# A change to a kernel

A Trainium2 kernel in Tile. Each change is traced through the code before it is run; then its result is given, and at the end why.

## The reference

~~~python
import numpy as np
def setup_inputs():
    B, H, S = (2, 8, 2112)
    max_rel = 16
    return {'logits': np.random.randn(B, H, S, S).astype(np.float32), 'rel_bias': np.random.randn(H, 2 * max_rel + 1).astype(np.float32)}
def reference(logits, rel_bias):
    B, H, S, _ = logits.shape
    max_rel = 16
    pos = np.arange(S)
    rel = pos[:, None] - pos[None, :]
    rel_clipped = np.clip(rel, -max_rel, max_rel) + max_rel
    bias = rel_bias[:, rel_clipped].copy()
    logits = logits + bias[None, :, :, :]
    logits = logits - logits.max(axis=-1, keepdims=True)
    exp = np.exp(logits)
    return (exp / exp.sum(axis=-1, keepdims=True)).astype(np.float32)
import numpy as _np_drawn
_drawn = setup_inputs
def setup_inputs():
    _np_drawn.random.seed(92544728)
    return _drawn()
~~~

## The kernel

This version passes the check below.

~~~python
from contextlib import ExitStack
import concourse.bass as bass
import concourse.tile as tile
from concourse import bass_utils, mybir
from concourse._compat import with_exitstack
FP32 = mybir.dt.float32
I32 = mybir.dt.int32
EXP = mybir.ActivationFunctionType.Exp
ALU = mybir.AluOpType
ENG = mybir.EngineType
@with_exitstack
def kernel_body(
    ctx: ExitStack,
    tc: tile.TileContext,
    logits: bass.AP,
    rel_bias: bass.AP,
    out: bass.AP,
):
    nc = tc.nc
    P = 128
    B, H, S, S2 = logits.shape
    assert S == S2
    MR = 16
    W = 2 * MR + 1
    ROWS = B * H * S // P
    PB = S // ROWS
    assert ROWS * P == B * H * S and PB * ROWS == S and PB == H == 8
    R = 6
    NBUF = 4
    STEP = R * NBUF
    N = ROWS // R
    HALF = R // 2
    assert ROWS % STEP == 0
    MW = S + ROWS - 1
    FW = S + STEP - 1
    BIG = 3.0e38
    io = ctx.enter_context(tc.tile_pool(name="io", bufs=1))
    X = [io.tile([P, R * S], FP32, tag=f"X{b}", name=f"X{b}") for b in range(NBUF)]
    F = io.tile([P, FW], FP32, tag="F", name="F")
    rbS = io.tile([P, W], FP32, tag="rbS", name="rbS")
    nmax = io.tile([P, STEP], FP32, tag="nmax", name="nmax")
    tot = io.tile([P, STEP], FP32, tag="tot", name="tot")
    rec = io.tile([P, STEP], FP32, tag="rec", name="rec")
    ip = io.tile([P, 3, PB], I32, tag="ip", name="ip")
    ps = ctx.enter_context(tc.tile_pool(name="ps", bufs=1, space=bass.MemoryType.PSUM))
    M = ps.tile([P, 4096], FP32, tag="M", name="M")
    def view(t, offset, dims):
        return bass.AP(tensor=t.tensor, offset=t.offset + offset, ap=[[list(t.ap[0])[0], P]] + dims)
    def rows(t, j, n):
        return bass.AP(tensor=t.tensor, offset=t.offset + j * S, ap=[[ROWS * S, P], [1, n * S]])
    with tc.tile_critical(no_gpsimd_drain=True):
        ld = [nc.alloc_semaphore(f"ld{b}") for b in range(NBUF)]
        st = [nc.alloc_semaphore(f"st{b}") for b in range(NBUF)]
        added = nc.alloc_semaphore("added")
        expd = nc.alloc_semaphore("expd")
        scaled = nc.alloc_semaphore("scaled")
        inv = nc.alloc_semaphore("inv")
        rb = nc.alloc_semaphore("rb")
        pre = nc.alloc_semaphore("pre")
        idx = nc.alloc_semaphore("idx")
        dve = nc.alloc_semaphore("dve")
        def take(eng, sem, n):
            eng.wait_ge(sem, n).then_inc(sem, -n)
        def load(j, b):
            nc.sync.dma_start(out=X[b][:, :], in_=rows(logits, j, R)).then_inc(ld[b], 16)
        def store(j, b, s0=0, n=R):
            take(nc.sync, scaled, n)
            nc.sync.dma_start(
                out=rows(out, j + s0, n), in_=X[b][:, s0 * S : (s0 + n) * S]
            ).then_inc(st[b], 16)
        for r in range(R):
            nc.sync.dma_start(
                out=X[0][:, r * S : (r + 1) * S], in_=rows(logits, r, 1)
            ).then_inc(ld[0] if r == R - 1 else pre, 16)
        for n in range(1, NBUF):
            load(n * R, n)
        rbB = view(F, 0, [[1, H * W]])
        nc.scalar.dma_start(
            out=rbB,
            in_=bass.AP(tensor=rel_bias.tensor, offset=rel_bias.offset, ap=[[0, P], [1, H * W]]),
        ).then_inc(rb, 16)
        nc.gpsimd.iota(ip[:, 0], pattern=[[0, PB]], base=0, channel_multiplier=1).then_inc(idx, 1)
        nc.gpsimd.iota(ip[:, 2], pattern=[[1, PB]], base=0, channel_multiplier=0).then_inc(idx, 1)
        v = nc.vector
        done = [0]
        def then(ins):
            done[0] += 1
            ins.then_inc(dve, 1)
        def settle():
            v.wait_ge(dve, done[0])
        SC = H * W
        mask = [F[:, SC + i * PB : SC + (i + 1) * PB] for i in range(9)]
        dp, dh, eq, hm, gt, le, lt, ra, rz = mask
        v.wait_ge(idx, 2)
        then(v.tensor_scalar(out=ip[:, 1], in0=ip[:, 0], scalar1=3, scalar2=7,
                             op0=ALU.logical_shift_right, op1=ALU.bitwise_and))
        settle()
        then(v.tensor_tensor(out=dh, in0=ip[:, 1], in1=ip[:, 2], op=ALU.subtract))
        then(v.tensor_scalar(out=ip[:, 0], in0=ip[:, 0], scalar1=7, scalar2=None, op0=ALU.bitwise_and))
        settle()
        then(v.tensor_tensor(out=dp, in0=ip[:, 0], in1=ip[:, 2], op=ALU.subtract))
        then(v.tensor_scalar(out=hm, in0=dh, scalar1=0.0, scalar2=None, op0=ALU.is_equal))
        settle()
        for m, op in ((eq, ALU.is_equal), (gt, ALU.is_gt), (le, ALU.is_le), (lt, ALU.is_lt)):
            then(v.tensor_scalar(out=m, in0=dp, scalar1=0.0, scalar2=None, op0=op))
        v.wait_ge(rb, 16)
        settle()
        then(v.tensor_tensor(
            out=view(F, 0, [[W, H], [1, W]]), in0=view(F, 0, [[W, H], [1, W]]),
            in1=view(F, SC + 3 * PB, [[1, H], [0, W]]), op=ALU.mult))
        settle()
        then(v.tensor_reduce(out=rbS[:, :], in_=view(F, 0, [[1, W], [W, H]]),
                             axis=mybir.AxisListType.X, op=ALU.add))
        settle()
        low, high = rbS[:, W - 1 : W], rbS[:, 0:1]
        then(v.tensor_scalar(out=ra, in0=gt, scalar1=low, scalar2=None, op0=ALU.mult))
        then(v.tensor_scalar(out=rz, in0=gt, scalar1=low, scalar2=None, op0=ALU.mult))
        then(v.tensor_tensor(
            out=view(F, 0, [[W, PB], [1, W]]), in0=view(F, SC + 2 * PB, [[1, PB], [0, W]]),
            in1=view(rbS, W - 1, [[0, PB], [-1, W]]), op=ALU.mult))
        settle()
        then(v.scalar_tensor_tensor(out=ra, in0=le, scalar=high, in1=ra, op0=ALU.mult, op1=ALU.add))
        then(v.scalar_tensor_tensor(out=rz, in0=lt, scalar=high, in1=rz, op0=ALU.mult, op1=ALU.add))
        settle()
        U = ROWS - 1 - MR
        then(v.tensor_tensor(
            out=view(M, U, [[ROWS, PB], [1, W]]), in0=view(F, 0, [[W, PB], [1, W]]),
            in1=view(F, SC + 8 * PB, [[1, PB], [0, W]]), op=ALU.add))
        then(v.tensor_copy(out=view(M, U + W, [[ROWS, PB], [1, ROWS - W]]),
                           in_=view(F, SC + 7 * PB, [[1, PB], [0, ROWS - W]])))
        then(v.tensor_copy(out=M[:, 0:U], in_=low.to_broadcast([P, U])))
        then(v.tensor_copy(out=M[:, U + PB * ROWS : MW], in_=high.to_broadcast([P, MW - U - PB * ROWS])))
        settle()
        def strip(j):
            v.tensor_copy(out=F[:, :], in_=M[:, bass.ds(ROWS - STEP - j, FW)]).then_inc(dve, 1)
        def add(b):
            take(v, ld[b], 16)
            for r in range(b * R, (b + 1) * R):
                x = X[b][:, (r - b * R) * S : (r - b * R + 1) * S]
                v.tensor_tensor_reduce(
                    out=x, in0=x, in1=F[:, STEP - 1 - r : STEP - 1 - r + S], scale=-1.0, scalar=BIG,
                    op0=ALU.add, op1=ALU.min, accum_out=nmax[:, r : r + 1],
                ).then_inc(added, 1)
        def exps(b):
            for r in range(b * R, (b + 1) * R):
                x = X[b][:, (r - b * R) * S : (r - b * R + 1) * S]
                take(nc.scalar, added, 1)
                nc.scalar.activation(
                    out=x, in_=x, func=EXP, scale=-1.0, bias=nmax[:, r : r + 1],
                    accum_out=tot[:, r : r + 1],
                ).then_inc(expd, 1)
        def scale(b):
            for r0 in range(b * R, (b + 1) * R, HALF):
                take(v, expd, HALF)
                v.reciprocal(out=rec[:, r0 : r0 + HALF], in_=tot[:, r0 : r0 + HALF]).then_inc(inv, 1)
                take(v, inv, 1)
                for r in range(r0, r0 + HALF):
                    x = X[b][:, (r - b * R) * S : (r - b * R + 1) * S]
                    v.tensor_scalar_mul(out=x, in0=x, scalar1=rec[:, r : r + 1]).then_inc(scaled, 1)
        v.sem_inc(dve, -done[0])
        take(v, pre, 16 * (R - 1))
        with nc.Fori(0, ROWS - STEP + 1, STEP, engines=[ENG.DVE]) as j:
            strip(j)
            take(v, dve, 1)
            for b in range(NBUF):
                add(b)
                scale(b)
        with nc.Fori(0, ROWS // STEP, 1, engines=[ENG.Activation]):
            for b in range(NBUF):
                exps(b)
        store(0, 0)
        with nc.Fori(0, ROWS - 2 * STEP + 1, STEP, engines=[ENG.SP]) as j:
            for b in range(NBUF):
                store(j + (b + 1) * R, (b + 1) % NBUF)
                take(nc.sync, st[b], 16)
                load(j + (b + NBUF) * R, b)
        for n in range(N - NBUF + 1, N - 1):
            store(n * R, n % NBUF)
        store((N - 1) * R, (N - 1) % NBUF, 0, HALF)
        store((N - 1) * R, (N - 1) % NBUF, HALF, R - HALF)
        for b in range(NBUF):
            take(nc.sync, st[b], 32 if b == (N - 1) % NBUF else 16)
_INS = ['logits', 'rel_bias']
_OUTS = [((2, 8, 2112, 2112), 'float32')]
def kernel(**inputs):
    import numpy as _np
    import concourse.bacc as _bacc
    import concourse.tile as _tile
    from concourse import mybir as _mybir
    from concourse.bass_utils import run_bass_kernel_spmd as _run
    nc = _bacc.Bacc("TRN2", target_bir_lowering=False, num_devices=1)
    arrays, args = {}, []
    for name in _INS:
        a = _np.ascontiguousarray(inputs[name])
        if a.dtype.kind in "iu":
            a = a.astype(_np.int64)
        arrays[f"in_{name}_dram"] = a
        args.append(nc.dram_tensor(f"in_{name}_dram", a.shape, _mybir.dt.from_np(a.dtype), kind="ExternalInput").ap())
    for i, (shape, dtype) in enumerate(_OUTS):
        dt = _mybir.dt.from_np(_np.dtype(dtype))
        args.append(nc.dram_tensor(f"out_{i}_dram", shape, dt, kind="ExternalOutput").ap())
    with _tile.TileContext(nc) as tc:
        kernel_body(tc, *args)
    r = _run(nc, [arrays], core_ids=[0])
    got = tuple(r.results[0][f"out_{i}_dram"] for i in range(len(_OUTS)))
    return got[0]
~~~

## The check

Each version is built for the chip and then run in the instruction-level simulator with its race detector on. The run must end, and the outputs must be finite and agree with the reference within bounds. A version can fail by a data race, a semaphore race, a deadlock, NaN or inf, wrong values, a read of memory that it has not written, or a refusal by the build. The simulator fills memory that was never written with NaN and refuses most reads of bytes that still belong to an earlier tile. Tile gives a tile its slot at its first write; tiles of one tag take their slots in the order in which the code first writes them, while other ready work may be reordered; a deadlock over slots is found when the kernel is built.

## Change 1, to the kernel above

~~~diff
--- before.py
+++ after.py
@@ -56,7 +56,6 @@
         scaled = nc.alloc_semaphore("scaled")
         inv = nc.alloc_semaphore("inv")
         rb = nc.alloc_semaphore("rb")
-        pre = nc.alloc_semaphore("pre")
         idx = nc.alloc_semaphore("idx")
         dve = nc.alloc_semaphore("dve")
         def take(eng, sem, n):
@@ -68,17 +67,14 @@
             nc.sync.dma_start(
                 out=rows(out, j + s0, n), in_=X[b][:, s0 * S : (s0 + n) * S]
             ).then_inc(st[b], 16)
-        for r in range(R):
-            nc.sync.dma_start(
-                out=X[0][:, r * S : (r + 1) * S], in_=rows(logits, r, 1)
-            ).then_inc(ld[0] if r == R - 1 else pre, 16)
-        for n in range(1, NBUF):
+        nc.scalar.dma_start(
+            out=bass.AP(tensor=F.tensor, offset=F.offset, ap=[[PB * list(F.ap[0])[0], P // PB], [1, H * W]]),
+            in_=bass.AP(
+                tensor=rel_bias.tensor, offset=rel_bias.offset, ap=[[0, P // PB], [1, H * W]]
+            ),
+        ).then_inc(rb, 16)
+        for n in range(NBUF):
             load(n * R, n)
-        rbB = view(F, 0, [[1, H * W]])
-        nc.scalar.dma_start(
-            out=rbB,
-            in_=bass.AP(tensor=rel_bias.tensor, offset=rel_bias.offset, ap=[[0, P], [1, H * W]]),
-        ).then_inc(rb, 16)
         nc.gpsimd.iota(ip[:, 0], pattern=[[0, PB]], base=0, channel_multiplier=1).then_inc(idx, 1)
         nc.gpsimd.iota(ip[:, 2], pattern=[[1, PB]], base=0, channel_multiplier=0).then_inc(idx, 1)
         v = nc.vector
@@ -91,6 +87,9 @@
         SC = H * W
         mask = [F[:, SC + i * PB : SC + (i + 1) * PB] for i in range(9)]
         dp, dh, eq, hm, gt, le, lt, ra, rz = mask
+        Q = 32
+        RB, RT, RC, RW = [SC + 9 * PB + 2 * Q * i for i in range(4)]
+        then(v.memset(F[:, RB : RB + 2 * Q], 0.0))
         v.wait_ge(idx, 2)
         then(v.tensor_scalar(out=ip[:, 1], in0=ip[:, 0], scalar1=3, scalar2=7,
                              op0=ALU.logical_shift_right, op1=ALU.bitwise_and))
@@ -109,8 +108,17 @@
             out=view(F, 0, [[W, H], [1, W]]), in0=view(F, 0, [[W, H], [1, W]]),
             in1=view(F, SC + 3 * PB, [[1, H], [0, W]]), op=ALU.mult))
         settle()
-        then(v.tensor_reduce(out=rbS[:, :], in_=view(F, 0, [[1, W], [W, H]]),
+        then(v.tensor_reduce(out=F[:, RB : RB + W], in_=view(F, 0, [[1, W], [W, H]]),
                              axis=mybir.AxisListType.X, op=ALU.add))
+        settle()
+        then(v.transpose(out=F[:, RT : RT + 2 * Q], in_=F[:, RB : RB + 2 * Q]))
+        settle()
+        then(v.tensor_copy(out=view(F, RC, [[Q, 2], [PB, Q // PB], [1, PB]]),
+                           in_=view(F, RT, [[Q, 2], [PB, Q // PB], [0, PB]])))
+        settle()
+        then(v.transpose(out=F[:, RW : RW + 2 * Q], in_=F[:, RC : RC + 2 * Q]))
+        settle()
+        then(v.tensor_copy(out=rbS[:, :], in_=F[:, RW : RW + W]))
         settle()
         low, high = rbS[:, W - 1 : W], rbS[:, 0:1]
         then(v.tensor_scalar(out=ra, in0=gt, scalar1=low, scalar2=None, op0=ALU.mult))
@@ -158,7 +166,6 @@
                     x = X[b][:, (r - b * R) * S : (r - b * R + 1) * S]
                     v.tensor_scalar_mul(out=x, in0=x, scalar1=rec[:, r : r + 1]).then_inc(scaled, 1)
         v.sem_inc(dve, -done[0])
-        take(v, pre, 16 * (R - 1))
         with nc.Fori(0, ROWS - STEP + 1, STEP, engines=[ENG.DVE]) as j:
             strip(j)
             take(v, dve, 1)
~~~

### Trace

1. The diff, hunk by hunk.
 - Hunk 1 deletes the semaphore `pre`.
 - Hunk 2 deletes the six one-row loads of `X[0]` and makes `load(n * R, n)` cover n = 0..3. The rel_bias DMA moves ahead of them, and its destination in `F` now has leading dimension `[PB * step, P // PB]`. Its increment is still `rb` by 16.
 - Hunk 3 adds `Q`, the column offsets `RB, RT, RC, RW` in `F`, and a memset of `F[:, RB : RB + 2 * Q]`.
 - Hunk 4 sends the `tensor_reduce` to `F[:, RB : RB + W]` instead of `rbS`, then adds transpose, copy, transpose and a copy into `rbS`.
 - Hunk 5 deletes `take(v, pre, 16 * (R - 1))`.

2. Constants. ROWS = 2·8·2112/128 = 264, PB = 2112/264 = 8, W = 33, H·W = 264, so SC = 264. STEP = 24 and FW = 2112 + 23 = 2135. The masks take columns 264 to 335. RB = 336, RT = 400, RC = 464, RW = 528, and the last column used is 591. That is below 2135, so every new slice lies inside `F`, and the four areas and the masks do not overlap. No tile is added.

3. Does dropping `pre` leave `X[0]` unguarded? Before, five rows incremented `pre` to 80 and the sixth incremented `ld[0]`. Now `load(0, 0)` writes all of `X[0]` with one DMA that adds 16 to `ld[0]`, and `add(0)` begins with `take(v, ld[b], 16)`. By the Trainium skill's DMA page, the full 16 means all the data has landed. In the SP loop `take(nc.sync, st[b], 16)` precedes each reload, and `ld[0]` has been taken down to 0 before `scaled` can reach the store. The removed waits and increments match, and nothing else names `pre`.

4. Vector semaphore count. The memset is wrapped in `then`, so `done` is 1 when it is issued, and the first `settle()` waits for 2 after the shift. Every later addition is also in `then`, and `v.sem_inc(dve, -done[0])` uses the final total after the last `settle()`. `strip` then adds 1 and `take(v, dve, 1)` removes it. The count closes at 0.

5. Orders inside hunk 4. The memset writes columns 336 to 399, and the reduce overwrites 336 to 368. Several `settle()` calls stand between them. Reduce to transpose, transpose to copy, copy to transpose, transpose to `rbS`, and `rbS` to `low`/`high` each have a `settle()` between. Does the transpose read columns 369 to 399 unwritten? The memset gave those 0.0 on all 128 partitions. RT is written for 64 columns. The RC copy writes 2·4·8 = 64 columns. RW is written for 64 and read for 33.

6. Does the spread give the right values? The Trainium skill's VectorE page describes the transpose as independent 32×32 blocks. So for quadrant q, block b: RT[32q+i, 32b+k] = RB[32q+k, 32b+i]. The copy reads column 32b + 8g and repeats it over 32b + 8g .. +7. After the second transpose, RW[32q+i, 32b+k] = RB[32q + 8·(i//8), 32b+k]. Partition 13 therefore takes row 8, partition 127 takes row 120, and column 32 comes from block 1, k = 0. The head of p is (p >> 3) & 7, the same for p and its leader. The values that reach `rbS` depend on rows 0, 8, ..., 120 only, and those would be correct.

7. The new DMA destination. Its dimension 0 is step 8 rows, count 16: partitions 0, 8, 16, ..., 120. Each gets 264 contiguous elements. The source has shape [16, 264] with step 0, which is a legal repeated source. The partition step is carried in dim 0, and no later dim crosses partitions. `v.wait_ge(rb, 16)` still precedes the first read.

8. Who writes columns 0 to 263 on the other 112 partitions before the first read? Before the change the destination was `view(F, 0, [[1, H * W]])`, whose leading dimension is P = 128. Now only 16 partitions are written. The reader is unchanged in extent: `view(F, 0, [[W, H], [1, W]])` as both output and `in0` of the `tensor_tensor` with `ALU.mult`, with `view` giving `[step, P]`, so 128 partitions by 264 columns. Candidates for an earlier writer: the memset covers columns 336 to 399 only; the mask operations write columns 264 to 335; the two iotas write `ip`; `strip(j)`, which writes all of `F`, comes only after the preamble. `F` is a fresh tile of a one-buffer pool. None covers columns 0 to 263 on partition 1.

9. Following partition 1. `in0` there is the simulator's fill for unwritten bytes, NaN. The mask `hm` on partition 1 is 1 for head 0 and 0 for the others, and NaN times 0 stays NaN. Were that read let through, the multiply would write NaN over columns 0 to 263, and `tensor_reduce` would put NaN in columns 336 to 368 of partition 1. The first transpose would move it to column 401 of quadrant 0's rows. The RC copy reads columns 400, 408, 416, 424 of the first block, so column 401 is dropped. The NaN therefore does not reach `rbS` or the output. But the multiply has already read 112 partitions of never-written bytes; dropping the result later does not undo that read. Correction to step 6's reach: it covers the values, not the legality of the reads that feed them.

10. Remaining places. The memset, transposes and copies act on fp32 in SBUF on Vector, and each pair of views has equal counts. The rel_bias DMA and the memset touch disjoint columns. The later write of columns 0 to 263, `eq` times reversed `rbS`, covers all partitions and 264 columns, so reads after it are defined.

11. Weighing. Loads, counts, orders and the spread all close. What stands is the head multiply reading `F[:, 0:264]` on 112 partitions that the narrowed DMA no longer fills. It is met on every schedule, in the preamble, before Vector reaches any logits row. The NaN it would make would be discarded by the strided copy, so the output could be right if only outputs were examined; the check also counts reads of unwritten memory. The forecast is a failure at that multiply, as a read of memory never written.

Verdict before the run: it reads memory that it has not written, or goes out of bounds (chance of passing: 10 in 100).

### Result

The version read memory that it had not written, or went out of bounds.

~~~text
RuntimeError: Attempt to read data for sbuf tensor F_62 (id: 10) accessed memory that's partially uninitialized
~~~

## Trying a fix

Steps 8 and 9 found it: the message's sbuf tensor `F_62` is `F`, and "partially uninitialized" fits columns 0 to 263, filled on 16 of 128 partitions. A repair can give the other 112 defined values before the `ALU.mult`, ordered before the narrowed DMA's write.

~~~diff
--- before.py
+++ after.py
@@ -57,4 +57,5 @@
         inv = nc.alloc_semaphore("inv")
         rb = nc.alloc_semaphore("rb")
+        pre = nc.alloc_semaphore("pre")
         idx = nc.alloc_semaphore("idx")
         dve = nc.alloc_semaphore("dve")
@@ -68,4 +69,6 @@
                 out=rows(out, j + s0, n), in_=X[b][:, s0 * S : (s0 + n) * S]
             ).then_inc(st[b], 16)
+        nc.vector.memset(F[:, 0 : H * W], 0.0).then_inc(pre, 1)
+        nc.scalar.wait_ge(pre, 1)
         nc.scalar.dma_start(
             out=bass.AP(tensor=F.tensor, offset=F.offset, ap=[[PB * list(F.ap[0])[0], P // PB], [1, H * W]]),
~~~

The memset defines columns 0 to 263 on all 128 partitions, and the Scalar wait on `pre` places the DMA's write after it. The multiply waits for `rb`, which follows both. `pre` has one increment and one wait, and `done` is untouched. The other partitions carry zeros that the strided copy drops. What remains is a fault behind the first, most likely in the two transposes or the copy between them, so a pass is likely but not certain. Chance of passing: 88 in 100.

The patched version passed the check.

The run confirms that defining columns 0 to 263 of `F` before the narrowed DMA is enough for this check; the patched version was not run on a chip. The patch makes the read a defined one. The values reaching `rbS` stay the same, by the copy's arithmetic, so the patch only quiets the check. The order before the DMA is needed only because this memset also writes the DMA's 16 partitions; `nc.scalar.wait_ge(pre, 1)` keeps it. Widening the DMA to `P` partitions would also mend it, but would undo the narrowing.

## Why change 1 failed

The deciding rule, that bytes a Vector instruction reads must have been written even where the result is later dropped, comes from the check and the message. The message names no instruction, but in the code the multiply is the first to read those bytes, and the version that fills them first passed. The passing kernel had the same multiply, but its DMA wrote all 128 partitions. By the copy's arithmetic only the checker objects; the chip was not run.

The trace in hindsight. Step 8 decided it, by comparing the 16 partitions written with the 128 read and ruling out every other writer. Step 9's path is incomplete: it names column 401 only, but column 368 lies in the second block, so partition 1's row would land in columns 401 and 433. The copy takes neither, so the bad data would be dropped before `rbS`. The failing run stopped on a read, before any output was compared. The patched version keeps the head spread through two transposes and the single `load` of `X[0]`, so the conclusions of steps 3 to 7 hold in the simulator. It declares a semaphore `pre` again, but for another order: the memset before the rel_bias DMA, not the row loads.

To carry over. When a DMA's destination is narrowed to some partitions, check every later reader of that tile for its full partition count and find who writes the rest, even if a later step discards those rows.
